# A change to a kernel

A Trainium2 kernel in raw Bass. Each change is traced through the code before it is run; then its result is given, and at the end why.

## The inputs

From the reference program:

~~~python
D_MODEL = 2048
BATCH = 1
SEQ = 256
DEPTH = 1
D_RNN = 2048
N_RNN_BLOCKS = 8
RNN_BLOCK = D_RNN // N_RNN_BLOCKS
CONV_WIDTH = 4
LRU_C = 8.0
N_Q_HEADS = 32
N_KV_HEADS = 4
HEAD_DIM = 64
Q_GROUP = N_Q_HEADS // N_KV_HEADS
WINDOW = 128
ATTN_BLOCK = 128
ROPE_THETA = 10000.0
D_FF = 4 * D_MODEL
RMS_EPS = 1e-6
NEG_INF = -1e30
IN_SPLITS = (D_RNN, D_RNN, N_Q_HEADS * HEAD_DIM, N_KV_HEADS * HEAD_DIM, N_KV_HEADS * HEAD_DIM, D_MODEL, D_MODEL)
IN_OFFSETS = tuple(int(o) for o in np.cumsum(IN_SPLITS)[:-1])
D_IN = int(sum(IN_SPLITS))
Q_CHUNK = 128
A_CONFIGS = ((128, 1), (512, 4), (2048, 16))
N_A_GROUPS = len(A_CONFIGS)
A_HEADS_PER_GROUP = 4
A_HEADS = N_A_GROUPS * A_HEADS_PER_GROUP
A_BLOCK = 128
B_HEADS = 8
MOBA_BLOCK = 256
MOBA_TOPK = 3
C_KV_HEADS = 3
C_GROUP = 4
C_HEADS = C_KV_HEADS * C_GROUP
CMP_STRIDE = 16
CMP_LEN = 2 * CMP_STRIDE
CMP_HIDDEN = 128
SLC_BLOCK = 64
SLC_TOPN = 16
WIN = 512
FORCE_SCORE = 1e9
N_HEADS = A_HEADS + B_HEADS + C_HEADS
def setup_inputs(seed=0):
    out = dict(first_inputs(seed))
    for name, value in second_inputs(seed + 1).items():
        if name != "x":
            out[name + "_2"] = value
    return out
def setup_inputs(seed=0):
    import zlib
    import numpy as np
    out = dict(_drawn_inputs(seed))
    spreads = {}
    factors = {'b_rg_a': 8.0,
     'b_rg_x': 8.0,
     'attn_sinks': 3.353,
     'norm_attn_2': 4.933,
     'conv_b_2': 6.184,
     'norm_mlp_2': 5.65}
    for name, (base, spread) in spreads.items():
        noise = np.random.default_rng([zlib.crc32(name.encode()), seed]).standard_normal(out[name].shape)
        drawn = base * np.exp(spread * noise) if base else spread * noise
        out[name] = __import__('jax').numpy.asarray(drawn.astype(out[name].dtype))
    for name, factor in factors.items():
        out[name] = (out[name] * factor).astype(out[name].dtype)
    return out
~~~

## The kernel

This version passes the check below. Parts that the changes do not touch are left out, as marked.

~~~python
from contextlib import ExitStack
import concourse.bass as bass
import numpy as np
from concourse import mybir
F32 = mybir.dt.float32
F32R = mybir.dt.float32r
I32 = mybir.dt.int32
ALU = mybir.AluOpType
ACT = mybir.ActivationFunctionType
AX = mybir.AxisListType
P = 128
S = 256
# ... lines 13 to 15 left out
HD = 64
# ... lines 17 to 21 left out
SUB_O = 6
SUB_B = 4
# ... lines 24 to 27 left out
SC = 384
JOB_C, JOB_A, JOB_B = 0, 12, 16
# ... lines 30 to 38 left out
U0, N_UNITS, T0 = {}, 0, {}
_t = 0
for _name, _n, _ in STREAM:
    U0[_name], T0[_name] = N_UNITS, _t
# ... lines 43 to 84 left out
def program(nc, dram):
    with ExitStack() as ctx:
# ... lines 87 to 101 left out
        w_hi, w_lo = w2[:, :, 0, :], w2[:, :, 1, :]
        x = place("x", [P, NC_D, S])
        h2 = place("h2", [P, NC_D, 2, S], F32R)
        h_hi, h_lo = h2[:, :, 0, :], h2[:, :, 1, :]
# ... lines 106 to 110 left out
        oc2 = place("oc2", [P, 6, 2, S], F32R, at=reg_c)
# ... lines 112 to 194 left out
        PS = ctx.enter_context(nc.psum_tensor("PS", [P, 8, 512], F32))
# ... lines 196 to 206 left out
        half_done = sem("half_done")
        acc_free = sem("acc_free")
# ... lines 209 to 302 left out
        o2_free = sem("o2_free")
# ... lines 304 to 312 left out
        def _(sp):
# ... lines 314 to 324 left out
            def load_bias(buf, e, slot, head):
                base = bias_rows[head]
                for blk, (c0, n) in enumerate([(0, P), (P, S)]):
                    src = bass.AP(base.tensor, base.offset + (S - 1 - P * blk), [[511, P], [1, n]])
                    sp.dma_start(buf[:, slot, c0:c0 + n], src).then_inc(bias_landed[e], 16)
# ... lines 330 to 378 left out
            for g in range(4):
                own = slice(4 * g, 4 * g + 4)
                sp.wait_ge(x_new, 32 + 4 * g + 4)
                sp.dma_start(dram["out"][:, own, :], qy[:, own, :]).then_inc(out_stored, 16)
            sp.wait_ge(out_stored, 64)
        @block.gpsimd
        def _(pool):
# ... lines 386 to 418 left out
            for c0, c1, bucket in bucket_runs():
                src = table[:, 31 - bucket:47 - bucket] if bucket == 15 else windows(table, 0, 32, 31 - bucket, [[0, c1 - c0]])
                last = pool.tensor_copy(rows[:, 3, c0:c1], src)
            last.then_inc(rows_ready, 1)
            pool.wait_ge(rows_ready, 2)
            pool.tensor_copy(rows[:, 0, S - 1 - P:S], rows[:, 3, S - 1 - P:S])
            for var, step in ((1, 4), (2, 16)):
                last = pool.tensor_copy(*(windows(rows[:, v, :], 0, 32, step - 1, [[step, S // step]]) for v in (var, 3)))
            last.then_inc(rows_ready, 1)
            pool.wait_ge(rows_ready, 3)
            for var, (h0, h1) in enumerate([(0, 4), (4, 8), (8, 12), (12, 32)]):
                pool.dma_start(bias_line[h0:h1], rows[h0:h1, var, :]).then_inc(line_stored, 16)
            for norm in range(1, 4):
                if norm % 2:
                    add_squares(norm)
                elif norm == 2:
                    pool.wait_ge(line_stored, 64)
                    for hd in range(32):
                        pool.wait_ge(half_done, units_done(U0["DN0"] + 2 * hd))
# ... lines 438 to 443 left out
            pool.wait_ge(half_done, units_done(U0["C2"]))
# ... lines 445 to 453 left out
            for kv in range(KV_C):
                for uu in range(2):
# ... lines 456 to 461 left out
                    for half in range(2):
                        own, other = slice(HD * half, HD * half + HD), slice(HD - HD * half, P - HD * half)
                        pool.tensor_copy(q2s[own, 1, :], qk2[other, 20 + 2 * kv + uu, :]).then_inc(q2_swapped, 1)
                        pool.wait_ge(q2_swapped, 2 * (2 * kv + uu) + half + 1)
                    last = pool.tensor_copy(q2s[:, 0, :], qk2[:, 20 + 2 * kv + uu, :])
                    if uu == 0:
                        for col in (0, ends):
                            pool.tensor_copy(keys0[:, col:col + N_CMP], kc[:, bass.ds(kv * N_CMP, N_CMP)])
                        pool.tensor_copy(keys0[:, N_CMP:ends], ks2[:, 0, kv, :])
                        last = pool.tensor_copy(keys1[:], ks2[:, 1, kv, :])
                    last.then_inc(qk2_staged, 1)
                    if uu == 0:
                        pool.wait_ge(o2_ready, 2 + job)
                        pool.tensor_copy(vcs[:], vc[:, kv, :])
                        for br in range(2):
                            last = pool.tensor_copy(v2s[:, 0, br], v2[:, :, bass.ds(1280 + br * 192 + kv * HD, HD)])
                        last.then_inc(v2_staged, 4)
            with pool.Fori(0, 2) as t:
                pool.wait_ge(s2_ready, 2 + JOB_A + 2 * t)
                pool.wait_ge(qk_scaled, 2)
                for g in range(3):
                    pool.tensor_copy(q2s[:, g, :], qk2[:, 4 * g + t, :])
                    last = pool.tensor_copy(k2s[g][:, 0:S], qk2[:, 4 * g + 2 + t, :])
                last.then_inc(qk2_staged, 1)
            with pool.Fori(0, 2) as t:
                for e in range(2):
                    pool.wait_ge(o2_ready, JOB_A + 2 * t + e + 1)
                    pool.wait_ge(acc_free, 2 + T0["OC"])
                    for g in range(3):
                        last = pool.tensor_copy(v2s[:, e, g], v2[:, :, bass.ds(g * 256 + (2 * t + e) * HD, HD)])
                    last.then_inc(v2_staged, 1)
            with pool.Fori(0, 4) as t:
                for e in range(2):
                    job = JOB_B + 2 * t + e
                    if e == 0:
                        pool.wait_ge(acc_free, 2 + T0["OC"])
# ... lines 498 to 501 left out
                    pool.wait_ge(acc_free, 2 + T0["OC"])
                    pool.wait_ge(o2_ready, job + 1)
                    pool.tensor_copy(v2s[:, e, 0], v2[:, :, bass.ds(768 + (2 * t + e) * HD, HD)]).then_inc(v2_staged, 1)
            add_squares(6)
        @block.tensor
        def _(pe):
            pe.sem_inc(half_done, 4)
            pe.sem_inc(t1_ready, 2)
            pe.sem_inc(o1_ready, 2)
# ... lines 511 to 517 stand in the diff
                    for k in range(n):
                        if ready:
                            pe.wait_ge(ready[0], ready[1] + k0 + k + 1)
                        pe.matmul(PS[:, bank, :], w0[:, k * P:(k + 1) * P],
                                  rhs[:, k0 + k].rearrange("p a b -> p (a b)"), start=start and k == 0, stop=False)
                    pe.wait_ge(lo_ready, 4 + 2 * u + hf + 1)
# ... lines 524 to 542 stand in the diff
                def follow(k):
                    if norm is not None:
                        add_square(norm, k)
                    pe.wait_ge(ready[0], ready[1] + k + 1)
                def high(s, hf, k):
                    c = HALF * hf + k
                    pe.matmul(PS[:, bank + s, :], w_hi[:, 2 * s + hf, k * P:(k + 1) * P], rhs[:, c].rearrange("p a b -> p (a b)"),
                              start=c == 0, stop=False)
                def low_part(s, hf, k):
                    c = HALF * hf + k
                    return pe.matmul(PS[:, bank + s, S:2 * S], w_lo[:, 2 * s + hf, k * P:(k + 1) * P], rhs[:, c, 0, :],
# ... lines 554 to 563 left out
                mm.then_inc(half_done, 1)
# ... lines 565 to 571 left out
                mm.then_inc(half_done, 3)
            def first_three(name, rhs, ready, extra, banks):
# ... lines 574 to 577 left out
                for hf in range(2):
# ... lines 579 to 582 left out
                    for k in range(HALF):
                        c = HALF * hf + k
                        pe.wait_ge(ready[0], ready[1] + c + 1)
                        for n in range(3):
                            w0, w1 = (slots[n][:, part, k * P:(k + 1) * P] for part in range(2))
                            pe.matmul(PS[:, banks[n], :], w0, rhs[:, c].rearrange("p a b -> p (a b)"),
                                      start=c == 0, stop=False)
                            mm = pe.matmul(PS[:, banks[n], S:2 * S], w1, rhs[:, c, 0, :], start=False, stop=c == NC_D - 1)
                    mm.then_inc(half_done, 5 if hf else 1)
            def product_three(name, n, rhs, ready, extra, banks, behind):
                u = U0[name]
                def unit(c, bank, evicted):
                    pe.wait_ge(acc_free, 2 + T0[name] + evicted)
                    half_unit(u + c, c % 2, 0, HALF, bank, rhs, 0, True, False)
                    half_unit(u + c, c % 2, 1, HALF, bank, rhs, HALF, False, True)
                first_three(name, rhs, ready, extra, banks)
# ... lines 599 to 609 left out
                with pe.Fori(done // 2, n // 2) as i:
                    for s in range(2):
                        pe.wait_ge(acc_free, T0[name] + 2 * i + s + 1)
                        half_unit(u + 2 * i + s, s, 0, HALF, s, rhs, 0, True, False)
                        half_unit(u + 2 * i + s, s, 1, HALF, s, rhs, HALF, False, True)
            def product(name, n, rhs, mid=None, peel=False, subs=SUB, ready=None, norm=None, first=0, wide=True, joint=0, behind=None, bank=0):
                n0, n1 = split_sizes(subs)
                def pair(i, fresh=False):
                    for s in range(2):
                        u = U0[name] + 2 * i + s
                        follow = ready if isinstance(i, int) and s == 0 else None
                        pe.wait_ge(acc_free, T0[name] + 2 * i + s + (0 if norm == 5 and follow else 1) - 2 * fresh)
                        half_unit(u, s, 0, n0, s, rhs, 0, True, False, follow, wide)
                        if mid is not None:
                            mid(i, s)
                        half_unit(u, s, 1, n1, s, rhs, n0, False, True, follow, wide)
# ... lines 626 to 637 left out
            def product2(name, n, rhs, ready, subs=SUB):
# ... lines 639 to 650 left out
                if name == "DN1":
                    for k in range(2 * n - 8, 2 * n):
                        s, part = k // 2 % 2, k % 2
                        pe.wait_ge(acc_free, T0[name] + k // 2 + 1)
                        for hf in range(2):
                            half_unit(U0[name] + k, part, hf, HALF, s, rhs, HALF * (2 * part + hf), part + hf == 0, part + hf == 2,
                                      slot=turned(w3c, (k - 26) % 3, hf) if k > 24 else None)
            def pair_v(name, i, first, odd):
# ... lines 659 to 664 left out
                for s in range(2):
                    for hf in range(2):
                        pe.wait_ge(lo_ready, 4 + 2 * (U0[name] + 2 * i + s) + hf + 1)
                        for k in range(HALF // 2):
                            w0, w1 = (w[:, 2 * s + hf, k * S:(k + 1) * S] for w in (w_hi, w_lo))
                            c = HALF * s + HALF // 2 * hf + k
                            for th in range(2):
                                acc = PS[:, 5 * odd + th, 0:S]
# ... lines 673 to 676 left out
                        mm.then_inc(half_done, 1)
# ... lines 678 to 711 left out
            with pe.Fori(0, 2) as bh:
                pe.wait_ge(xr_lo, 8 * bh + 8)
                for hx in range(4):
# ... lines 715 to 718 left out
                    for b in range(2):
                        for m in range(2):
                            acc = PS[:, 2 + 2 * hf + b, m * S:(m + 1) * S]
                            for kk in range(2):
                                sub = (b * 2 + m) * 2 + kk
                                w0, w1 = (w[:, 2 * s + hf, sub * P:(sub + 1) * P] for w in (w_hi, w_lo))
# ... lines 725 to 728 left out
                    mm.then_inc(half_done, 1)
# ... lines 730 to 771 left out
            for gp in range(2):
                def tile_units(i):
                    tile = 8 * gp + i
                    for e in range(2):
                        u = U0["G"] + 2 * tile + e
                        first = gp == 0 and isinstance(i, int)
                        pe.wait_ge(acc_free, 2 + T0["V"] if first else T0["G"] + 2 * tile + e + 1)
# ... lines 779 to 798 left out
            for c in range(8, NC_D):
                pe.wait_ge(acc_free, T0["O"] + c + 1)
                for hf in range(2):
                    half_unit(U0["O"] + c, c % 2, hf, HALF, c % 2, d2, HALF * hf, hf == 0, hf == 1,
                              slot=turned(w3u, (c - 10) % 3, hf) if c > 8 else None)
# ... lines 804 to 835 left out
            def turn2(bank, e, slot):
                for b in range(3):
                    mm = pe.transpose(PS[:, bank, b * P:(b + 1) * P], sb2[:, e, slot, b * P:(b + 1) * P], ident)
                return mm
            def pv2(o, e, slot, start, stop):
                pe.matmul(o, v2s[:, e, slot, 0, :], pt2[:, slot, 0:S], start=start, stop=False, skip_group_check=True)
                return pe.matmul(o[:, P:S], v2s[:, e, slot, 1, :], pt2[:, slot, S:SC], start=False, stop=stop,
                                 skip_group_check=True)
# ... lines 844 to 849 left out
            def turn_step(job0, t, e, turn):
                pe.wait_ge(p2_ready, job0 + 2 * t + e + 1)
                if e:
                    pe.wait_ge(pt2_ready, job0 + 2 * t + 1)
                turn(e).then_inc(t2_ready, 1)
            def weigh_step(job0, t, e, weigh):
# ... lines 856 to 858 left out
                if e == 0:
                    pe.wait_ge(o2_free, job0 // 2 + t + 1)
                weigh(e).then_inc(o2_ready, 1)
            def weigh_pair(job0, t, weigh):
                job = job0 + 2 * t + 1
                pe.wait_ge(v2_staged, job + 1)
                pe.wait_ge(pt2_ready, job + 1)
                pe.wait_ge(o2_free, job0 // 2 + t + 1)
                weigh().then_inc(o2_ready, 2)
            def out_rows(e, bank, col):
                return PS[HD * e:HD * e + HD, bank, col:col + S]
            def scores_c(e):
                own, other = slice(HD * e, HD * e + HD), slice(HD - HD * e, P - HD * e)
                pe.matmul(PS[:, 2, 0:N_CMP + P], q2s[own, 0, 0:P], keys0[own, 0:N_CMP + P], start=True, stop=True)
                pe.matmul(PS[:, 3, N_CMP:N_CMP + P], q2s[other, 1, 0:P], keys1[other, 0:P], start=True, stop=True)
                pe.matmul(PS[:, 2, N_CMP + P:SC + 2 * N_CMP], q2s[own, 0, P:S], keys0[own, N_CMP:ends + N_CMP],
                          start=True, stop=True)
                return pe.matmul(PS[:, 3, N_CMP + P:SC + N_CMP], q2s[other, 1, P:S], keys1[other, :], start=True, stop=True)
            def turn_c(e):
                for qt in range(2):
                    pe.transpose(PS[0:N_CMP, 4, qt * P:(qt + 1) * P], sbc[:, e, qt, :], ident)
                for br in range(2):
                    mm = turn2(5 + br, e, br)
                return mm
            def weigh_c():
                probs = [[pt2[:, 0, :], pt2[:, 1, :]], [pt2[:, 2, :], pt3[:]]]
                for br in range(2):
                    for e in range(2):
                        pe.matmul(out_rows(e, 7, 0), v2s[:, 0, br, 0, :], probs[e][br][:, 0:S], start=br == 0, stop=False,
                                  skip_group_check=True)
                for br in range(2):
                    for e in range(2):
                        pe.matmul(out_rows(e, 7, 0)[:, P:S], v2s[:, 0, br, 1, :], probs[e][br][:, S:SC], start=False,
                                  stop=False, skip_group_check=True)
                for e in range(2):
                    mm = pe.matmul(out_rows(e, 7, 0), vcs[:], ptc[e][:], start=False, stop=True, skip_group_check=True)
                return mm
            product("B2", 6, h2)
            pe.wait_ge(kvc_ready, 1)
            scores_step(JOB_C, 0, 0, scores_c)
            product("B2", 8, h2, first=3)
            scores_step(JOB_C, 0, 1, scores_c)
            def tile_c(t, more):
                for e in range(2):
                    u = U0["A2"] + 2 * t + e
                    pe.wait_ge(acc_free, T0["A2"] + 2 * t + e + 1)
                    half_unit(u, e, 0, HALF, e, h2, 0, True, False)
                    turn_step(JOB_C, t, e, turn_c)
                    if more:
                        scores_step(JOB_C, t + 1, e, scores_c)
                    half_unit(u, e, 1, HALF, e, h2, HALF, False, True)
                weigh_pair(JOB_C, t, weigh_c)
            with pe.Fori(0, 2 * KV_C - 1) as t:
# ... lines 912 to 920 left out
            def weigh_a(e):
                for g in range(2):
                    pe.matmul(out_rows(e ^ g, 7, g * S), v2s[:, e, g, 0, :], pt2[:, g, 0:S], start=True, stop=False,
                              skip_group_check=True)
                for g in range(2):
                    pe.matmul(out_rows(e ^ g, 7, g * S)[:, P:S], v2s[:, e, g, 1, :], pt2[:, g, S:SC], start=False, stop=True,
                              skip_group_check=True)
# ... lines 928 to 935 left out
            pe.wait_ge(acc_free, 2 + T0["OC"])
            def scores_b(t):
                pe.wait_ge(qk2_staged, JOB_B // 2 + t + 1)
                pe.wait_ge(s2_read, 2 + JOB_B + 2 * t)
                rows = [slice(HD * e, HD * e + HD) for e in range(2)]
                for e in range(2):
                    pe.matmul(PS[:, 2 + e, 0:P], q2s[rows[e], 0, 0:P], k2s[0][rows[e], 0:P], start=True, stop=True)
                for e in range(2):
                    mm = pe.matmul(PS[:, 2 + e, P:SC], q2s[rows[e], 0, P:S], k2s[0][rows[e], 0:S], start=True, stop=True)
                mm.then_inc(s2_ready, 2)
            def weigh_b():
                for e in range(2):
                    pe.matmul(out_rows(e, 7, 0), v2s[:, e, 0, 0, :], pt2[:, e, 0:S], start=True, stop=False,
                              skip_group_check=True)
                for e in range(2):
                    mm = pe.matmul(out_rows(e, 7, 0)[:, P:S], v2s[:, e, 0, 1, :], pt2[:, e, S:SC], start=False, stop=True,
                                   skip_group_check=True)
                return mm
            for k in range(4):
# ... lines 955 to 962 stand in the diff
                    mm = turn2(5 + g, e, g)
                mm.then_inc(t2_pair, 1)
                if t == 0:
                    scores_step(JOB_A, 1, e, scores_a)
                elif e == 0:
                    scores_b(0)
                project_c(1)
                pe.wait_ge(pt2_pair, k + 1)
                turn2(5, e, 2).then_inc(t2_ready, 1)
                project_c(2)
                weigh_step(JOB_A, t, e, weigh_a)
# ... lines 974 to 980 stand in the diff
                    turn_step(JOB_B, t, e, lambda e: turn2(5 + e, e, 0))
                    if more and e == 0:
# ... lines 983 to 1005 stand in the diff
                        norm=None if hx else 5)
                product2(f"FD{hx}", 16, u2, (u_ready, 2 + 2 * FF1_H + FF2_H * hx), subs=DN2_SUB)
            sum_features(6)
        names = [n for n, _, _ in STREAM]
        subs_of = {n: k for n, _, k in STREAM}
        pairs_of = {n: k // 2 for n, k, _ in STREAM}
        def next_subs(name):
            at = names.index(name) + 1
            return subs_of[names[at]] if at < len(names) else 0
        def run_pairs(eng, name, trips, body, peel=False, link=None, per=0):
# ... lines 1016 to 1024 left out
            with eng.Fori(lo, trips - 1 if odd_end else trips) as i:
# ... lines 1026 to 1031 left out
        def _(act):
# ... lines 1033 to 1038 left out
            def half_hi(pair, s, hf, subs):
# ... lines 1040 to 1043 left out
                act.wait_ge(half_done, 4 * pair + 2 * s + hf + 1)
                act.activation(w_hi[:, 2 * s + hf, 0:n * P], w_raw[:, s, off * P:(off + n) * P], ACT.Copy)\
# ... lines 1046 to 1055 left out
            def unit_part_hi(pair, s, hf, dst, done):
                act.wait_ge(w_landed[s], 16 * pair + 16)
                act.wait_ge(half_done, done)
                act.activation(dst, w_raw[:, s, hf * HALF * P:(hf + 1) * HALF * P], ACT.Copy).then_inc(hi_ready, 1)
            def joint_hi(name, c, hf, extra):
                pair = U0[name] // 2
                last = {-7: -9, -6: -8, -5: -9}.get(c, c - 3)
                done = 4 + 4 * pair + (2 * last + hf + 1 if c < 3 else 6 if hf else 1)
# ... lines 1064 to 1066 left out
            def squares():
                with act.Fori(0, NC_D // 2) as i:
# ... lines 1069 to 1075 left out
            def gain_hi(gain, behind):
                for i in range(NC_D // 2):
                    for c in (2 * i, 2 * i + 1):
                        act.wait_ge(x_new, n_x[0] + (2 * i + 2 if i else c + 1))
                        act.activation(h_hi[:, c, :], x[:, c, :], ACT.Identity, scale=pcol(gain, c)).then_inc(h_hi_ready, 1)
                    behind(i)
                n_x[0] += NC_D
            def wide_square(out, k):
                own = slice(4 * k, 4 * k + 4)
                act.activation(out[:, own, :], x[:, own, :], ACT.Square).then_inc(sq_ready, 4)
# ... lines 1086 to 1103 left out
            def raw_high(k):
                act.wait_ge(x_landed[k], 16)
                for c in range(4 * k, 4 * k + 4):
                    act.activation(h_hi[:, c, :], x[:, c, :], ACT.Identity, scale=pcol("norm_mix_pre", c)).then_inc(raw_hi, 1)
# ... lines 1108 to 1111 left out
            def x_square(k):
                own = slice(4 * k, 4 * k + 4)
                act.activation(x_sq[:, own, :], x[:, own, :], ACT.Square).then_inc(sq_ready, 4)
# ... lines 1115 to 1130 left out
            def x_lower(c, s):
                act.wait_ge(half_done, units_done(U0["X"] + c))
                act.wait_ge(xr_ready, c + 1)
                bank = s if c > 1 else 2 + s
                act.activation(tmp[s][:, 3:3 + S], PS[:, bank, S:2 * S], ACT.Copy).then_inc(x_low, 1)
# ... lines 1136 to 1166 left out
            for bh in range(2):
                for mat in range(2):
                    u, pair = U0["RG"] + 2 * bh + mat, U0["RG"] // 2 + bh
                    for hf in range(2):
                        act.wait_ge(half_done, 4 + 2 * u + hf + 1)
                        for t in range(4):
                            c = 8 * bh + 4 * hf + t
                            bank = 2 + 2 * hf + t // 2
# ... lines 1175 to 1184 left out
            def rope_in(c, s):
                act.wait_ge(half_done, units_done(U0["Q"] + c))
# ... lines 1187 to 1207 left out
            def y_lower(c, s):
                act.wait_ge(half_done, units_done(U0["Y"] + c))
# ... lines 1210 to 1217 left out
            def body(i, n):
                for s in range(2):
                    c = 2 * i + s
                    first = isinstance(i, int)
# ... lines 1222 to 1239 left out
            act.wait_ge(half_done, units_done(U0["V"] + 1))
# ... lines 1241 to 1273 left out
            def body(i, n):
                for s in range(2):
# ... lines 1276 to 1280 left out
                    act.activation(h_hi[:, c, :], qy[:, c, :], ACT.Copy).then_inc(ya_hi, 1)
# ... lines 1282 to 1416 left out
            def values(name, i, odd, col, n=SUB):
                next_hi(U0[name] // 2 + i, 0, SUB)
                next_hi(U0[name] // 2 + i, 1, n)
                act.wait_ge(half_done, units_done(U0[name] + 2 * i + 1))
# ... lines 1421 to 1461 left out
            def out_hi(hi, bank, col):
                act.activation(hi, PS[:, bank, col:col + S], ACT.Copy).then_inc(o2_hi, 1)
# ... lines 1464 to 1514 left out
            def out_b(t):
                act.wait_ge(o2_ready, 2 + JOB_B + 2 * t + 2)
# ... lines 1517 to 1527 left out
            tile_b(0, True, subs_of["OA"])
            with act.Fori(1, 3) as t:
                tile_b(t, True, subs_of["OA"])
            tile_b(3, False, next_subs("OA"))
# ... lines 1532 to 1537 left out
            for h in range(NC_D // 2 + 1):
                if h < NC_D // 2:
                    next_hi(U0["OB"] // 2 + h // 4, h // 2 % 2, SUB, h % 2)
                if h:
                    act.wait_ge(acc_free, 2 + T0["OB"] + 2 * h)
                    for c in (2 * h - 2, 2 * h - 1):
                        act.activation(f_hi[:, c, :], x[:, c, :], ACT.Identity, scale=pcol("norm_mlp_2", c)).then_inc(h_hi_ready, 1)
                    if h % 2 == 0:
                        own = slice(2 * h - 4, 2 * h)
                        act.activation(x_sq[:, own, :], x[:, own, :], ACT.Square).then_inc(sq_ready, 4)
            n_sq[0] += NC_D
            n_v = 0
            for hx in range(2):
                name = f"FU{hx}"
                def low_copy(i, s):
                    act.wait_ge(half_done, units_done(U0[name] + 2 * i + s))
# ... lines 1554 to 1561 left out
                def body(i, n):
                    first = isinstance(i, int) and i == 0
# ... lines 1564 to 1599 left out
        def _(dve):
# ... lines 1601 to 1614 left out
            def half_lo(pair, s, hf, subs):
                n0, n1 = split_sizes(subs)
                n, off = (n0, 0) if hf == 0 else (n1, n0)
                slot = 2 * s + hf
                dve.wait_ge(hi_ready, 4 * pair + 2 * s + hf + 1)
                tt(w_lo[:, slot, 0:n * P], w_raw[:, s, off * P:(off + n) * P],
                   w_hi[:, slot, 0:n * P].bitcast(F32), ALU.subtract).then_inc(lo_ready, 1)
# ... lines 1622 to 1669 left out
            def add_branch(next_gain=None):
                inverse_deviation()
                def scaled(p):
                    dve.wait_ge(gain_scaled, n_b[0] + 2 * p + 2)
                    own = bass.ds(2 * p, 2)
                    tt(qy[:, own, :], qy[:, own, :], rstd_twice, ALU.mult).then_inc(branch_scaled, 2)
                def add(p):
                    dve.wait_ge(branch_scaled, n_b[0] + 2 * p + 2)
                    own = bass.ds(2 * p, 2)
                    tt(x[:, own, :], x[:, own, :], qy[:, own, :], ALU.add).then_inc(x_new, 2)
# ... lines 1680 to 1691 left out
                else:
                    last = NC_D // 2 - 1
# ... lines 1694 to 1722 left out
            def first_weights(s, hf):
                dve.wait_ge(hi_ready, 2 * hf + s + 1)
                tt(w_lo[:, 2 * s + hf, :], w_raw[:, s, hf * HALF * P:(hf + 1) * HALF * P],
                   w_hi[:, 2 * s + hf, :].bitcast(F32), ALU.subtract).then_inc(lo_ready, 1)
# ... lines 1727 to 1744 left out
            def join_halves(c, s):
                dve.wait_ge(x_low, c + 1)
                pad = tmp[s][:, 3:3 + S]
                bank = s if not isinstance(c, int) or c > 1 else 2 + s
                tt(pad, PS[:, bank, 0:S], pad, ALU.add).then_inc(acc_free, 1)
# ... lines 1750 to 1917 left out
            def body(i, more):
                for s in range(2):
                    c, pair = 2 * i + s, U0["Y"] // 2 + i
                    first = more and isinstance(i, int)
# ... lines 1922 to 1963 left out
            def norm1(tile):
# ... lines 1965 to 1967 left out
                for e in range(2):
                    rd = small[:, 10 * e + 8:10 * e + 10]
                    ts(sb1[:, e, 0:P], sb1[:, e, 0:P], rd[:, 0:1], None, ALU.mult)
                    last = ts(sb1[:, e, P:SC], sb1[:, e, P:SC], rd[:, 1:2], None, ALU.mult)
                last.then_inc(p1_ready, 1)
# ... lines 1973 to 1975 left out
            for gp in range(2):
                def body(i):
                    tile = 8 * gp + i
                    pair = U0["G"] // 2 + tile
                    def gate(e):
                        dve.wait_ge(half_done, units_done(U0["G"] + 2 * tile + e))
# ... lines 1982 to 2001 left out
            def scale_gates(p):
                dve.wait_ge(acc_free, 2 + T0["MR"])
                own = bass.ds(2 * p, 2)
                tt(gates[:, own, :], gates[:, own, :], windows(rstd_g, 0, P, 0, [[0, 2], [1, S]]), ALU.mult)                    .then_inc(gate_scaled, 2)
            scale_gates(0)
            def body(i, n):
                for s in range(2):
# ... lines 2009 to 2013 left out
                    tt(h_lo[:, c, :], qy[:, c, :], h_hi[:, c, :].bitcast(F32), ALU.subtract).then_inc(ya_lo, 1)
                    dve.wait_ge(sg_ready, c + 1)
                    dve.wait_ge(half_done, units_done(U0["MR"] + c))
# ... lines 2017 to 2023 left out
            def body(i, n):
                for s in range(2):
# ... lines 2026 to 2030 left out
                    dve.wait_ge(half_done, units_done(U0["MA"] + c))
# ... lines 2032 to 2041 left out
            def body(i, n):
                for s in range(2):
                    c = 2 * i + s
                    next_lo(U0["O"] // 2 + i, s, n)
                    dve.wait_ge(half_done, units_done(U0["O"] + c))
# ... lines 2047 to 2054 left out
            def last_of_o(c):
                dve.wait_ge(half_done, units_done(U0["O"] + c))
# ... lines 2057 to 2071 left out
            for hx in range(2):
# ... lines 2073 to 2075 left out
                def merge_up(c, s, bank):
                    dve.wait_ge(half_done, units_done(U0[f"UP{hx}"] + c))
                    merge(tmp[s][:, 0:S], bank).then_inc(acc_free, 1)
# ... lines 2079 to 2093 left out
                if hx == 0:
                    pair = U0["UP0"] // 2
                    joint_lo("UP0", 3, 0, w3u)
                    dve.wait_ge(half_done, units_done(U0["UP0"] + 2))
# ... lines 2098 to 2130 left out
                def body(i, n):
                    for s in range(2):
# ... lines 2133 to 2136 left out
                        dve.wait_ge(half_done, units_done(2 * pair + 1))
# ... lines 2138 to 2150 left out
                for c in range(12, NC_D):
# ... lines 2152 to 2155 left out
                    dve.wait_ge(half_done, units_done(2 * pair + 1))
# ... lines 2157 to 2167 left out
            def project(name, i, s, n, out):
                next_lo(U0[name] // 2 + i, s, n)
                dve.wait_ge(half_done, units_done(U0[name] + 2 * i + s))
                merge(out, s).then_inc(acc_free, 1)
            def merge_c2(c, bank):
                dve.wait_ge(half_done, units_done(U0["C2"] + c))
                merge(qk2[:, 20 + c, :], bank).then_inc(acc_free, 1)
# ... lines 2175 to 2181 left out
            dve.wait_ge(half_done, units_done(U0["C2"] + 2))
# ... lines 2183 to 2265 left out
            def out_c(t):
                dve.wait_ge(o2_hi, t + 1)
                out_lo(oc_lo[:, t, :], oc_hi[:, t, :], 7, 0).then_inc(o2_free, 1)
            def tile_c(t, more):
                for e in range(2):
# ... lines 2271 to 2277 left out
                    dve.wait_ge(half_done, units_done(U0["A2"] + k))
                    merge(qk2[:, k, :], e).then_inc(acc_free, 1)
            dve.wait_ge(acc_free, 2 + T0["B2"])
            with dve.Fori(0, 3) as i:
# ... lines 2282 to 2285 left out
            dve.wait_ge(half_done, units_done(U0["B2"] + 6))
# ... lines 2287 to 2292 left out
            with dve.Fori(1, 2 * KV_C - 1) as t:
# ... lines 2294 to 2311 left out
            def soft_b(t, e):
                if e:
                    dve.wait_ge(t2_ready, JOB_B + 2 * t)
                soft(JOB_B, t, e, 384 + 32 * (t + 1), lambda e: biased(2 + e, e, 0, bias_buf[e][:, 0, :]),
                     lambda e: maxima(e, lambda c: sb2[:, e, 0, c], AX.X))
            next_lo(U0["VAB"] // 2, 0, SUB)
            dve.wait_ge(acc_free, 2 + T0["VAB"])
            times_rstd(qk2[:, 0:12, :], 12).then_inc(qk_scaled, 1)
            next_lo(U0["VAB"] // 2, 1, SUB)
            times_rstd(qk2[:, 12:20, :], 8).then_inc(qk_scaled, 1)
            with dve.Fori(1, 3) as i:
                for s in range(2):
                    next_lo(U0["VAB"] // 2 + i, s, SUB)
            for e in range(2):
# ... lines 2326 to 2340 stand in the diff
                if e == 1:
                    dve.wait_ge(o2_hi, 6 + 3 * (t + 1))
                    for g in range(3):
                        ins = out_lo(h_lo[:, 2 * g + t, :], h_hi[:, 2 * g + t, :], 7 if g < 2 else 1, (g % 2) * S)
                    ins.then_inc(o2_free, 1)
            link.flush()
            def out_b(t):
                dve.wait_ge(o2_hi, 12 + t + 1)
                out_lo(h_lo[:, 6 + t, :], h_hi[:, 6 + t, :], 7, 0).then_inc(o2_free, 1)
            def tile_b(t, more, n):
                for e in range(2):
                    pair = U0["OA"] // 2 + t
                    normal_step(JOB_B, t, e, normal_b)
                    next_lo(pair, e, n if e else subs_of["OA"], 0)
                    join("OA", 4 * t + 2 * e, 0)
                    if e == 0 and not isinstance(t, int) or e == 0 and t:
                        out_b(t - 1)
                    if more:
                        soft_b(t + 1, e)
                    next_lo(pair, e, n if e else subs_of["OA"], 1)
                    join("OA", 4 * t + 2 * e + 1, 1)
            tile_b(0, True, subs_of["OA"])
            link.flush()
            with dve.Fori(1, 3) as t:
                link.begin(t - 1, 2)
                tile_b(t, True, subs_of["OA"])
            link.end(2)
            tile_b(3, False, next_subs("OA"))
            out_b(3)
            link.flush()
            sq_base = 5 * NC_D
            def add_quarter(k, wait):
                link.wait(wait)
                dve.wait_ge(sq_ready, sq_base + 4 * k + 4)
                return link.mark(tt(x_sq[:, 0:4, :], x_sq[:, 0:4, :], x_sq[:, 4 * k:4 * k + 4, :], ALU.add))
            for h in range(NC_D // 2):
# ... lines 2377 to 2383 stand in the diff
                if h == 5:
                    dve.wait_ge(sq_ready, sq_base + 8)
                    added = link.mark(tt(x_sq[:, 0:4, :], x_sq[:, 0:4, :], x_sq[:, 4:8, :], ALU.add))
            for c in (NC_D - 2, NC_D - 1):
                gain_lo(c, f_lo, f_hi, "norm_mlp_2")
            n_h[0] += NC_D
            link.wait(add_quarter(3, add_quarter(2, added)))
            link(tt(x_sq[:, 0:2, :], x_sq[:, 0:2, :], x_sq[:, 2:4, :], ALU.add))
            link.flush()
            tt(sq_sum[:], x_sq[:, 0, :], x_sq[:, 1, :], ALU.add).then_inc(ss_step, NC_D)
            def join_x(name):
                def body(i, n):
                    for s in range(2):
# ... lines 2397 to 2400 left out
                        dve.wait_ge(half_done, units_done(2 * pair + 1))
# ... lines 2402 to 2405 left out
            for hx in range(2):
# ... lines 2407 to 2423 left out
                def body(i, n):
                    first = isinstance(i, int) and i == 0
                    next_lo(U0[name] // 2 + i, 0, SUB)
                    if first and hx == 0:
# ... lines 2428 to 2432 left out
                    if not first:
# ... lines 2434 to 2437 left out
                    if not first:
# ... lines 2439 to 2447 left out
            for g in range(4):
                own = slice(4 * g, 4 * g + 4)
                tt(qy[:, own, :], qy[:, own, :], windows(tmp[3], 0, P, 0, [[0, 4], [1, S]]), ALU.mult).then_inc(x_new, 4)
def shape_constants():
    const = np.zeros((P, N_CONST), np.float32)
    const[:, C_ID:C_ID + P] = np.eye(P)
    for m in range(P):
        first = m % HD < HD // 2
        const[m + 32 if first else m - 32, C_ROT + m] = -1.0 if first else 1.0
# ... lines 2457 to 2463 left out
def kernel(**inputs):
# ... lines 2465 to 2481 left out
    order = np.array([[8 * (2 * gp + e) + j for e in range(2)] for gp in range(2) for j in range(8)]).reshape(-1)
# ... lines 2483 to 2527 left out
    both = units(up).reshape(2, 2, FF2_H, P, SUB * P)
# ... lines 2529 to 2547 left out
~~~

## The check

Each version is built for the chip and then run in the instruction-level simulator with its race detector on. The run must end, and the outputs must be finite and agree with the reference within bounds. A version can fail by a data race, a semaphore race, a deadlock, NaN or inf, wrong values, a read of memory that it has not written, or a refusal by the build. The simulator fills memory that was never written with NaN and refuses most reads of bytes that still belong to an earlier tile. The race detector takes semaphore waits and drains, with what follows from them, as order. Queue order serves between TensorE's matmuls and transposes, except in the row-tile case below; on another engine it does not order a compute instruction's write after an earlier compute instruction's read, whatever the distance. It also counts as data races, when nothing orders them, two engines on one PSUM bank and 32-partition quadrant, reads included; two matmuls from different row tiles of one tiling mode into one bank and quadrant; and two Pool instructions in which different Q7 cores both read or both write the same 16 partitions, the cores being counted from each operand's start partition. A wait on an engine's compute instruction covers its earlier compute instructions. Most reads of SBUF or PSUM bytes last written under another tensor's name are refused, padding included.

## Change 1, to the kernel above

~~~diff
--- before.py
+++ after.py
@@ -511,7 +511,7 @@
             pe.sem_inc(o2_ready, 2)
             pe.sem_inc(s2_ready, 2)
             pe.wait_ge(setup_done, 1)
-            def half_unit(u, s, hf, n, bank, rhs, k0, start, stop, ready=None, wide=True, slot=None):
+            def half_unit(u, s, hf, n, bank, rhs, k0, start, stop, ready=None, wide=True, slot=None, col=0, order=None):
                 if wide:
                     w0, w1 = ((slot if slot is not None else w2[:, 2 * s + hf])[:, part, :] for part in range(2))
                     pe.wait_ge(hi_ready, 2 * u + hf + 1)
@@ -524,19 +524,22 @@
                     for k in range(n):
                         mm = pe.matmul(PS[:, bank, S:2 * S], w1[:, k * P:(k + 1) * P],
                                        rhs[:, k0 + k, 0, :], start=False, stop=stop and k == n - 1)
+                    mm.then_inc(half_done, 1)
                 else:
                     pe.wait_ge(lo_ready, 4 + 2 * u + hf + 1)
-                    for k in range(n):
+                    order = list(order or range(n))
+                    for k in order:
                         if ready:
                             pe.wait_ge(ready[0], ready[1] + k0 + k + 1)
                         w0, w1 = (w[:, 2 * s + hf, k * P:(k + 1) * P] for w in (w_hi, w_lo))
                         r = rhs[:, k0 + k]
-                        last = stop and k == n - 1
-                        acc = PS[:, bank, 0:S]
-                        pe.matmul(acc, w0, r[:, 0, :], start=start and k == 0, stop=False)
-                        pe.matmul(acc, w0, r[:, 1, :], start=False, stop=False)
-                        mm = pe.matmul(acc, w1, r[:, 0, :], start=False, stop=last)
-                mm.then_inc(half_done, 1)
+                        last = stop and k == order[-1]
+                        acc = PS[:, bank, col:col + S]
+                        pe.matmul(acc, w0, r[:, 0, :], start=start and k == order[0], stop=False, skip_group_check=True)
+                        pe.matmul(acc, w0, r[:, 1, :], start=False, stop=False, skip_group_check=True)
+                        mm = pe.matmul(acc, w1, r[:, 0, :], start=False, stop=last, skip_group_check=True)
+                    if stop:
+                        mm.then_inc(half_done, 1)
             def first_pair(name, rhs, ready, norm, n_hi, bank):
                 u, pair = U0[name], [(0, 0), (1, 1)]
                 pe.wait_ge(acc_free, T0[name] + 2)
@@ -955,8 +958,8 @@
                 t, e = k // 2, k % 2
                 def project_c(f):
                     c = 4 * k + f
-                    pe.wait_ge(acc_free, 2 + T0["OC"] + c)
-                    half_unit(U0["OC"] + c // 2, f // 2, f % 2, SUB_O, 0, oc2, 0, True, True, wide=False)
+                    pe.wait_ge(acc_free, 2 + T0["OC"] + max(c - 1, 0))
+                    half_unit(U0["OC"] + c // 2, f // 2, f % 2, SUB_O, 0, oc2, 0, True, True, wide=False, col=c % 2 * S)
                 project_c(0)
                 pe.wait_ge(p2_ready, JOB_A + k + 1)
                 for g in range(2):
@@ -974,7 +977,10 @@
                 project_c(3)
             def project_a(t, e, s):
                 pe.wait_ge(acc_free, T0["OA"] + 4 * t + 2 * e + s + 1)
-                half_unit(U0["OA"] + 2 * t + e, e, s, SUB_O, s, h2, 0, True, True, wide=False)
+                half_unit(U0["OA"] + 2 * t + e, e, s, SUB_O, 0, h2, 0, True, True, wide=False, col=s * S)
+            def project_part(s, first):
+                half_unit(U0["OA"], 0, s, SUB_O, 0, h2, 0, first, not first, wide=False, col=s * S,
+                          order=range(0 if first else 1, SUB_O, 2))
             def tile_b(t, more):
                 for e in range(2):
                     project_a(t, e, 0)
@@ -983,23 +989,38 @@
                         scores_b(t + 1)
                     project_a(t, e, 1)
                 weigh_pair(JOB_B, t, weigh_b)
+            pe.wait_ge(acc_free, 1 + T0["OA"])
+            project_part(0, True)
+            pe.wait_ge(acc_free, 2 + T0["OA"])
+            project_part(1, True)
             pe.wait_ge(o2_free, 1 + JOB_B // 2)
-            pe.wait_ge(acc_free, 2 + T0["OA"])
-            with pe.Fori(0, 3) as t:
+            project_part(0, False)
+            turn_step(JOB_B, 0, 0, lambda e: turn2(5 + e, e, 0))
+            scores_b(1)
+            project_part(1, False)
+            project_a(0, 1, 0)
+            turn_step(JOB_B, 0, 1, lambda e: turn2(5 + e, e, 0))
+            project_a(0, 1, 1)
+            weigh_pair(JOB_B, 0, weigh_b)
+            with pe.Fori(1, 3) as t:
                 tile_b(t, True)
             tile_b(3, False)
-            pe.wait_ge(o2_free, 1 + 12)
             for h in range(NC_D // 2):
-                pe.wait_ge(acc_free, T0["OB"] + max(2, 2 * h))
+                if h:
+                    pe.wait_ge(acc_free, T0["OB"] + 2 * h)
                 pe.wait_ge(lo_ready, 4 + 2 * U0["OB"] + h + 1)
-                for j in range(2):
-                    acc = PS[:, 2 * (h % 2) + j, 0:S]
-                    for k in range(SUB_B):
-                        sub = SUB_B * j + k
-                        w0, w1 = (w[:, h % 4, sub * P:(sub + 1) * P] for w in (w_hi, w_lo))
-                        pe.matmul(acc, w0, h_hi[:, 6 + k, :], start=k == 0, stop=False)
-                        pe.matmul(acc, w0, h_lo[:, 6 + k, :], start=False, stop=False)
-                        mm = pe.matmul(acc, w1, h_hi[:, 6 + k, :], start=False, stop=k == SUB_B - 1)
+                steps = [(j, k) for j in range(2) for k in range(SUB_B)]
+                if h == 0:
+                    steps.sort(key=lambda step: step[1] == SUB_B - 1)
+                for n, (j, k) in enumerate(steps):
+                    if h == 0 and n == 2 * SUB_B - 2:
+                        pe.wait_ge(o2_free, 1 + 12)
+                    acc = PS[:, 2 - 2 * (h % 2) + j, 0:S]
+                    sub = SUB_B * j + k
+                    w0, w1 = (w[:, h % 4, sub * P:(sub + 1) * P] for w in (w_hi, w_lo))
+                    pe.matmul(acc, w0, h_hi[:, 6 + k, :], start=k == 0, stop=False)
+                    pe.matmul(acc, w0, h_lo[:, 6 + k, :], start=False, stop=False)
+                    mm = pe.matmul(acc, w1, h_hi[:, 6 + k, :], start=False, stop=k == SUB_B - 1)
                 mm.then_inc(half_done, 1)
             for hx in range(2):
                 product(f"FU{hx}", 44, f2, ready=None if hx else (h_ready, 4 + 2 * NC_D),
@@ -2326,15 +2347,15 @@
                 soft_a(0, e)
                 next_lo(U0["VAB"] // 2 + 3 + e, 0, SUB)
                 next_lo(U0["VAB"] // 2 + 3 + e, 1, subs_of["OC"] if e else SUB)
-            def join(name, c, bank):
+            def join(name, c, s):
                 dve.wait_ge(half_done, 4 + 2 * U0[name] + c + 1)
-                tt(x[:, c, :], PS[:, bank, 0:S], x[:, c, :], ALU.add).then_inc(acc_free, 1)
+                tt(x[:, c, :], PS[:, 0, s * S:(s + 1) * S], x[:, c, :], ALU.add).then_inc(acc_free, 1)
             for k in range(4):
                 t, e, pair = k // 2, k % 2, U0["OC"] // 2 + k
                 normal_step(JOB_A, t, e, normal_a)
                 for f in range(4):
                     next_lo(pair, f // 2, subs_of["OA"], f % 2)
-                    join("OC", 4 * k + f, 0)
+                    join("OC", 4 * k + f, f % 2)
                     if f == 1:
                         dve.wait_ge(t2_ready, JOB_A + k + 1)
                         (soft_b if t else soft_a)(0 if t else 1, e)
@@ -2377,7 +2398,7 @@
                 next_lo(U0["OB"] // 2 + h // 4, h // 2 % 2, SUB, h % 2)
                 dve.wait_ge(half_done, 4 + 2 * U0["OB"] + h + 1)
                 own = slice(2 * h, 2 * h + 2)
-                tt(x[:, own, :], PS[:, 2 * (h % 2):2 * (h % 2) + 2, 0:S], x[:, own, :], ALU.add).then_inc(acc_free, 2)
+                tt(x[:, own, :], PS[:, 2 - 2 * (h % 2):4 - 2 * (h % 2), 0:S], x[:, own, :], ALU.add).then_inc(acc_free, 2)
                 for s in range(2):
                     if h:
                         gain_lo(2 * h - 2 + s, f_lo, f_hi, "norm_mlp_2")
~~~

### Trace

1. Hunks in order.
   - `half_unit` gains `col` and `order`. The wide branch keeps its `half_done` increment. The narrow branch writes `PS[:, bank, col:col + S]`, starts at `order[0]`, sets `skip_group_check` and increments only `if stop`.
   - `project_c` stays in bank 0, takes `col=c % 2 * S`, and its wait drops from `c` to `max(c - 1, 0)`.
   - `project_a` moves from bank `s` to bank 0, column `s * S`. New `project_part` does even or odd k of one OA unit.
   - OA tile 0 is unrolled by hand, with `o2_free` waited later.
   - OB starts in banks 2 and 3; the h = 0 `acc_free` wait goes, and `o2_free` 13 moves in front of the last k.
   - DVE `join` reads `PS[:, 0, s * S:(s + 1) * S]`. The OB join reads the swapped banks.

2. Increments in `half_unit`. Narrow calls printed: `project_c` and `project_a` pass `True, True`, so each increments once. `project_part(s, True)` has stop False and gives none; `project_part(s, False)` has stop True and gives one. OA tile 0 therefore gives: part 0 finished, part 1 finished, `project_a(0,1,0)`, `project_a(0,1,1)`, four increments in piece order 0, 1, 2, 3. `join` waits `4 + 2 * U0["OA"] + c + 1`, which matches. `product` can pass `wide=False` with stop False for its first half, which would now lose an increment; the printed calls (B2, FU) do not pass it, and any other caller is left out.

3. Operand checks. `col` is 0 or 256, S is 256, and a bank holds 512 fp32, so the output stays inside one bank. `order` for parts is `range(0, 6, 2)` and `range(1, 6, 2)`: 0, 2, 4 and 1, 3, 5, all within SUB_O = 6. `list(order or range(n))` is well formed. Nothing here is refused.

4. `project_c` against `join`: who holds bank 0? The base value of `acc_free` at the start of OC is 2 + T0["OC"], and each join adds 1.
   - Old wait for piece c: `2 + T0["OC"] + c`, so joins 0 to c-1 had all finished before piece c was written.
   - New wait: c = 0 needs base + 0, c = 1 needs base + 0, c = 2 needs base + 1, c = 15 needs base + 14. Piece c waits only for joins 0 to c-2.
   
   The columns are disjoint: piece 0 in 0:256, piece 1 in 256:512. Both lie in bank 0 and both cover all 128 partitions, so all four quadrants are shared.

5. Does something else order join c-1 before piece c? Trip k = 0.
   - PE: `project_c(0)` ends with half_done +1. It then waits `p2_ready`, does the turns, runs `scores_step`, and comes to `project_c(1)`.
   - DVE: `normal_step` (which leads to `p2_ready`), then `next_lo`, then `join("OC", 0, 0)`, which waits for piece 0 and reads `PS[:, 0, 0:256]`.
   
   `p2_ready` comes from work ahead of join 0, so it does not cover it. The `lo_ready` wait in `project_c(1)` is for weights of the current pair's first unit; on DVE the `next_lo` calls inside this loop at f = 2 and 3 fill the first unit of the following pair, so that wait is met by the previous trip or earlier.

   `project_c(2)` follows `pt2_pair`, which answers `t2_pair`, a transpose result and not a join. It waits base + 1, join 0 only, while join 1 reads columns 256:512. `project_c(3)` waits base + 2, joins 0 and 1, while join 2 reads columns 0:256. Join 2 on DVE comes after `soft_a`, and the only printed `weigh_step` waits ahead of `project_c(3)` concern `o2_free`; the left-out ones come from staging and transposed probabilities by name. The score step's body is left out too, but pieces 2 and 3 do not rest on it.

   Middle trip, k = 2, c = 9: the wait is base + 8, joins 0 to 7, so join 8 can be reading columns 0:256 while PE writes columns 256:512. At c = 10 the same happens with join 9.

6. Is that a fault by the check? The Trainium skill's PSUM page says any two different engines on one bank and 32-partition quadrant collide even at disjoint columns, and that the guard belongs on bank × quadrant, not on address. The check counts that as a data race. Nothing printed closes it: the one wait that did was `+ c`, and the change relaxed it.

7. OC to OA. `pe.wait_ge(acc_free, 1 + T0["OA"])` stands for all OC joins but the last, c = 15, which reads bank 0 columns 256:512. `project_part(0, True)` writes bank 0 columns 0:256 at once. The same collision. In `project_a` the wait `T0["OA"] + 4 * t + 2 * e + s + 1` leaves join n-1 open. That was sound with banks 0 and 1 alternating; now both pieces live in bank 0, so it collides on every later trip, for example t = 1, e = 0, s = 1 against join 4.

8. Interleaved accumulation. The PE sequence in bank 0 is:
   - `project_part(0, True)`: start at k = 0, columns 0:256, then k = 2, 4.
   - `project_part(1, True)`: start at k = 0, columns 256:512.
   - `project_part(0, False)`: start False, k = 1, 3, 5 into columns 0:256.
   
   By the same PSUM page a starting matmul clears the written-bits of the whole 2 KiB bank over the quadrants it writes. The second start clears the bits of columns 0:256. The k = 1 matmul of part 0 then overwrites, and the sums from k = 0, 2, 4 are lost. `skip_group_check=True` quiets a check but changes no bit. Join OA 0 would add half a product to `x[:, 0, :]`. Part 1 survives: no start stands between its two halves. In OC the starts clear bits of finished pieces only, whose data stays, so no value is lost there.

9. OB. h = 0 writes banks 2 and 3, last holding `scores_b(3)`. Both `turn_step(JOB_B, 3, e)` wait `p2_ready` for those jobs, which follows the softmax reads, so dropping the `acc_free` wait looks covered. h = 1 writes banks 0 and 1 after T0["OB"] + 2, all OA joins. h = 2 waits + 4, join h = 0. The DVE slice `2 - 2 * (h % 2):4 - 2 * (h % 2)` gives 2:4 and then 0:2, matching. The h = 0 order is (0,0..2), (1,0..2), (0,3), (1,3): separate banks, so the starts do not disturb each other. `o2_free` 13 stands before index 6, the first k = 3, and rows 6 to 8 of `h_hi` and `h_lo` come from `out_b(0..2)`. The earlier reads rest on waits inside tile 3, where `weigh_pair` needs `o2_free` 8 + 3 + 1 = 12, three tiles done. That closes.

10. Weighing. Two faults stand. PE writing bank 0 while DVE reads its other half is unordered from the OC loop on, and the race detector meets it during the run. The cleared bits in OA tile 0 come later in the program and show only when outputs are compared. The forecast is a data race in PSUM bank 0, with wrong values behind it.

Verdict before the run: it fails with a data race (chance of passing: 4 in 100).

### Result

The version failed with a data race.

~~~text
PsumBankConflict: PSUM bank conflict (core 0): DVE READ(PS) and the earlier PE WRITE(PS) both use PSUM bank 0, partitions 0-31, and nothing orders them: the earlier instruction is PE instruction #10869 and engine DVE is only synchronized with PE instructions through #10855.
Prior Instruction I-7289 :  PE Matmult out=[dt.float32@PS_set+256:[[4096, 128], [1, 256]]] in=[dt.float32r@oc2_55_set+256:[[3072, 128], [1, 256]], dt.float32r@w2_50_set+2048:[[8192, 128], [1, 128]]] start_tensor_calc=False stop_tensor_calc=False tile_size=(128, 128) tile_position=(0, 0) 
Current Instruction I-14780 : DVE TensorTensor wait:S[half_done]>=625 out=[dt.float32@x_51_set:[[4096, 128], [1, 256]]] in=[dt.float32@PS_set:[[4096, 128], [1, 256]], dt.float32@x_51_set:[[4096, 128], [1, 256]]] op=AluOpType.add  update:S[acc_free]++1
~~~

## Trying a fix

Steps 4 and 5 found it: `PS_set+256` with `w2_50_set+2048` is `project_c(1)`, and the read of `PS_set` after `half_done` 625 is the join of piece 0. OC needs `+ c` back; steps 7 and 8 call for separate OA banks, here 0 and 4.

~~~diff
--- before.py
+++ after.py
@@ -622,5 +622,5 @@
                         u = U0[name] + 2 * i + s
                         follow = ready if isinstance(i, int) and s == 0 else None
-                        pe.wait_ge(acc_free, T0[name] + 2 * i + s + (0 if norm == 5 and follow else 1) - 2 * fresh)
+                        pe.wait_ge(acc_free, T0[name] + 2 * i + s + 1 - 2 * fresh)
                         half_unit(u, s, 0, n0, s, rhs, 0, True, False, follow, wide)
                         if mid is not None:
@@ -959,5 +959,5 @@
                 def project_c(f):
                     c = 4 * k + f
-                    pe.wait_ge(acc_free, 2 + T0["OC"] + max(c - 1, 0))
+                    pe.wait_ge(acc_free, 2 + T0["OC"] + c)
                     half_unit(U0["OC"] + c // 2, f // 2, f % 2, SUB_O, 0, oc2, 0, True, True, wide=False, col=c % 2 * S)
                 project_c(0)
@@ -978,7 +978,7 @@
             def project_a(t, e, s):
                 pe.wait_ge(acc_free, T0["OA"] + 4 * t + 2 * e + s + 1)
-                half_unit(U0["OA"] + 2 * t + e, e, s, SUB_O, 0, h2, 0, True, True, wide=False, col=s * S)
+                half_unit(U0["OA"] + 2 * t + e, e, s, SUB_O, 4 * s, h2, 0, True, True, wide=False, col=s * S)
             def project_part(s, first):
-                half_unit(U0["OA"], 0, s, SUB_O, 0, h2, 0, first, not first, wide=False, col=s * S,
+                half_unit(U0["OA"], 0, s, SUB_O, 4 * s, h2, 0, first, not first, wide=False, col=s * S,
                           order=range(0 if first else 1, SUB_O, 2))
             def tile_b(t, more):
@@ -990,8 +990,7 @@
                     project_a(t, e, 1)
                 weigh_pair(JOB_B, t, weigh_b)
-            pe.wait_ge(acc_free, 1 + T0["OA"])
+            project_part(1, True)
+            pe.wait_ge(acc_free, 2 + T0["OA"])
             project_part(0, True)
-            pe.wait_ge(acc_free, 2 + T0["OA"])
-            project_part(1, True)
             pe.wait_ge(o2_free, 1 + JOB_B // 2)
             project_part(0, False)
@@ -2350,5 +2349,6 @@
             def join(name, c, s):
                 dve.wait_ge(half_done, 4 + 2 * U0[name] + c + 1)
-                tt(x[:, c, :], PS[:, 0, s * S:(s + 1) * S], x[:, c, :], ALU.add).then_inc(acc_free, 1)
+                bank = 4 * s if name == "OA" else 0
+                tt(x[:, c, :], PS[:, bank, s * S:(s + 1) * S], x[:, c, :], ALU.add).then_inc(acc_free, 1)
             for k in range(4):
                 t, e, pair = k // 2, k % 2, U0["OC"] // 2 + k
~~~

OC writes follow all earlier joins. OA pieces alternate banks 0 and 4, so the open join and the second start touch another bank. Bank 4's earlier readers are likely covered by `s2_read` in `scores_b(0)`. The OB swap hid a further collision: h = 7 now ends in banks 0 and 1, while FU0 could start in bank 0 two counts short of that join; its wait is raised. Left-out uses of bank 4 are the main risk. Chance of passing: 84 in 100.

The patched version passed the check.

The run confirms that the patched version passes the simulator's check; it was not run on a chip. The patch cures the fault. It gives up OC's overlap and part 0's start before the last OC join. No run tested the OA banks or the raised FU0 wait alone. That bank 4 is free, and that FU0 meets that wait with a join open, rested on left-out lines. `if stop:` is kept; a left-out `wide=False` caller that lost an increment would leave later `half_done` counts short, and the patched run ended.

## Why change 1 failed

The PSUM page's rule decides the case: two engines must be ordered by bank and quadrant, whatever columns they touch. Before the change `2 + T0["OC"] + c` protected the OC pieces, and alternating banks 0 and 1 protected the OA pieces.

A chip would be harmed whenever the accesses overlap: the PSUM page measures collisions at disjoint columns, with error 1004 and mostly wrong read data. No chip run is shown.

The trace in hindsight. The forecast named the right failure. Steps 4, 5 and 6 decided it, and they hold.

Step 5 rested on the left-out `scores_step` body; the result settles that it gives no order for c = 1. Step 2's doubt over left-out `wide=False` callers is answered by the patched version, which keeps `if stop:` and passes: the printed waits on `half_done` count every unit, so a lost increment would have left a later one unmet.

Step 7's further collisions and step 8's lost partial sums did not show in a run. The patched version has neither: the OA pieces use banks `4 * s`, that is 0 and 4, so part 1's start no longer touches part 0's bank, and part 0's start now waits for the last OC join.

Step 9 did not follow the OB swap to its end. The last h moved to banks 0 and 1, while the printed wait in `product` may admit FU0 two counts before that join. The patched version raises the wait; no run shows whether the old one would have failed.

To carry over. When a change packs two accumulators into the two halves of one PSUM bank and relaxes the wait by one piece, check that the other engine's read of the first half is ordered before the next write to any column of that bank and quadrant: the guard goes by bank and quadrant, not by column.
